# A change to a kernel

A Trainium2 kernel in raw Bass for eight cores. Each change is traced through the code before it is run; then its result is given, and at the end why.

## The inputs

From the reference program:

~~~python
D_MODEL = 1024
BATCH = 8
SEQ = 2048
DEPTH = 1
DEC_BATCH = 128
DEC_SEQ = 4
PAST_LEN = 16384
PAGE_SIZE = 128
D_MIX = D_MODEL
HEAD_DIM = 64
D_ATTN = D_MIX // 2
N_HEADS = D_ATTN // HEAD_DIM
N_KV_HEADS = 2
N_REP = N_HEADS // N_KV_HEADS
D_KV = N_KV_HEADS * HEAD_DIM
D_SSM = D_MIX - D_ATTN
SSM_GROUP = 16
N_SSM_GROUPS = D_SSM // SSM_GROUP
SSM_STATE = 64
WINDOW = 128
BLOCK = WINDOW
NUM_BUCKETS = 32
MAX_DISTANCE = 128
D_FF = 2816
D_IN = D_ATTN + 2 * D_KV + D_SSM
RMS_EPS = 1e-6
NEG_INF = -1e30
DT_MIN = 0.001
DT_MAX = 0.1
kernel_name = 'hymba_swa_sink_s5_macaron_step'
def setup_inputs(seed: int = 0) -> dict:
    key = jax.random.key(seed)
    ks = iter(jax.random.split(key, 40))
    f32 = jnp.float32
    def nrm(shape, scale):
        return jax.random.normal(next(ks), shape, f32) * scale
    w_buf = min(WINDOW, PAST_LEN)
    L, G, P, C = DEPTH, N_SSM_GROUPS, SSM_STATE, SSM_GROUP
    inp = {}
    inp['x_prompt'] = nrm((BATCH, SEQ, D_MODEL), 1.0)
    inp['x_sample'] = nrm((DEC_BATCH, DEC_SEQ, D_MODEL), 1.0)
    inp['cache_k'] = nrm((L, DEC_BATCH, w_buf, N_KV_HEADS, HEAD_DIM), 1.0)
    inp['cache_v'] = nrm((L, DEC_BATCH, w_buf, N_KV_HEADS, HEAD_DIM), 1.0)
    inp['state_ssm_re'] = nrm((L, DEC_BATCH, G, P), 0.3)
    inp['state_ssm_im'] = nrm((L, DEC_BATCH, G, P), 0.3)
    inp['rel_bias'] = nrm((NUM_BUCKETS, N_HEADS), 0.5)
    inp['ffn1_norm'] = 1.0 + nrm((L, D_MODEL), 0.01)
    inp['ffn1_w_gate'] = nrm((L, D_MODEL, D_FF), D_MODEL ** -0.5)
    inp['ffn1_w_up'] = nrm((L, D_MODEL, D_FF), D_MODEL ** -0.5)
    inp['ffn1_w_down'] = nrm((L, D_FF, D_MODEL), D_FF ** -0.5)
    inp['mix_norm'] = 1.0 + nrm((L, D_MODEL), 0.01)
    inp['w_in'] = nrm((L, D_MODEL, D_IN), D_MODEL ** -0.5)
    inp['sinks'] = nrm((L, N_HEADS), 0.5)
    inp['log_dt'] = jax.random.uniform(next(ks), (L, G), f32, math.log(DT_MIN), math.log(DT_MAX))
    inp['a_re'] = -0.5 + nrm((L, G, P), 0.01)
    inp['a_im'] = math.pi * jnp.arange(P, dtype=f32) + nrm((L, G, P), 0.01)
    inp['b_re'] = nrm((L, G, P, C), (2.0 * C) ** -0.5)
    inp['b_im'] = nrm((L, G, P, C), (2.0 * C) ** -0.5)
    inp['c_re'] = nrm((L, G, C, P), (2.0 * P) ** -0.5)
    inp['c_im'] = nrm((L, G, C, P), (2.0 * P) ** -0.5)
    inp['d_skip'] = nrm((L, D_SSM), 0.5)
    inp['w_glu'] = nrm((L, D_SSM, D_SSM), D_SSM ** -0.5)
    inp['b_glu'] = nrm((L, D_SSM), 0.01)
    inp['w_out'] = nrm((L, D_MIX, D_MODEL), D_MIX ** -0.5)
    inp['ffn2_norm'] = 1.0 + nrm((L, D_MODEL), 0.01)
    inp['ffn2_w_gate'] = nrm((L, D_MODEL, D_FF), D_MODEL ** -0.5)
    inp['ffn2_w_up'] = nrm((L, D_MODEL, D_FF), D_MODEL ** -0.5)
    inp['ffn2_w_down'] = nrm((L, D_FF, D_MODEL), D_FF ** -0.5)
    inp['final_norm'] = 1.0 + nrm((D_MODEL,), 0.01)
    return inp
~~~

## The kernel

This version passes the check below. Parts that the changes do not touch are left out, as marked.

~~~python
import contextlib
import numpy as np
import concourse.bass as bass
import concourse.mybir as mybir
from concourse.ap import AP as _AP
from concourse.bass_utils import run_bass_kernel_spmd
F32 = mybir.dt.float32
BF16 = mybir.dt.bfloat16
I32 = mybir.dt.int32
AF = mybir.ActivationFunctionType
ALU = mybir.AluOpType
NCORES = 8
D = 1024
KC = 8
DFF = 2816
NJ = 22
NJH = 11
# ... lines 18 to 22 left out
HALF = [[0, 1], [2, 3, 4]]
HBASE = [0, 1024]
HLEN = [1024, 1088]
HN = 256
# ... lines 27 to 30 left out
GELU_K = 1.0 / 0.044715
# ... lines 32 to 63 left out
    def add(self, name, step):
        sig = Sig(self.es.enter_context(self.nc.semaphore("s_" + name)), step)
        self.every.append(sig)
        return sig
    def dma(self, name):
        if name not in self.dmas:
            self.dmas[name] = self.add("d_" + name, 16)
        return self.dmas[name]
# ... lines 72 to 75 left out
    def matmul(self, *a, **k):
        return self
# ... lines 78 to 84 left out
    def wait_ge(self, sig, key):
        if self.counting:
            return
        v = sig.at[key]
        if self.upto.get(sig, 0) < v:
            self.upto[sig] = v
            self.e.wait_ge(sig.sem, v)
    def after(self, toks):
        for sig, key in toks:
            self.wait_ge(sig, key)
# ... lines 95 to 119 left out
class Mem:
# ... lines 121 to 129 left out
    def sb(self, name, shape, dt):
        return self.es.enter_context(self.nc.sbuf_tensor(name, list(shape), dt))
    def io(self):
# ... lines 133 to 162 left out
        self.din("cst_eye", [128, 32])
        self.din("x0", [128, 16, 2, 16])
# ... lines 165 to 170 stand in the diff
        self.xT = sb("xT_s", [128, KC * NT], F32)
        self.hA = sb("hA_s", [128, KC * 1024], BF16)
        self.hB = sb("hB_s", [128, KC * 1088], BF16)
        self.aT = sb("aT_s", [128, NJH * 1088], BF16)
        self.wf = [sb("wf%d" % i, [128, 2048], BF16) for i in range(3)]
# ... lines 176 to 181 stand in the diff
        self.phi2 = sb("phi2_s", [128, 16], I32)
        self.L4 = sb("L4_s", [128, 2, 16], F32)
        self.x0 = sb("x0_s", [128, 16, 2, 16], F32)
        self.XbS = sb("XbS_s", [128, 16, 2, 16], BF16)
        self.stp = sb("stp_s", [128, 16, 2], F32)
        self.stW = sb("stW_s", [128, 16, 2], F32)
        self.stI = sb("stI_s", [128, 2, 16], F32)
        self.turn = sb("turn_s", [128, 2, 16], F32)
        self.XbL = sb("XbL_s", [128, 16, 2], BF16)
        self.sgc = sb("sgc_s", [128, 2], F32)
        self.dsk = sb("dsk_s", [128, 4], F32)
        self.bgl = sb("bgl_s", [128, 4], F32)
        self.BT = sb("BT_s", [128, 2, 8, 128], BF16)
        self.ident = sb("ident_s", [128, 128], BF16)
        self.ones1 = sb("ones1_s", [128, 64], BF16)
        self.BTsc = sb("BTsc_s", [128, 2, 16, 4, 4], BF16)
        self.BTsn = sb("BTsn_s", [128, 4, 64], BF16)
        self.ES = sb("ES_s", [128, 4], F32)
        self.norms = sb("norms_s", [128, 4, KC], F32)
        self.ones = sb("ones_s", [128, 128], BF16)
        self.epst = sb("eps_s", [128, 1], F32)
        self.sgt = sb("sg_s", [128, 1024], F32)
        self.rtt = sb("rt_s", [128, 1024], F32)
        self.xbx = sb("xbx_s", [128, 520], BF16)
        self.ysmp = sb("ysmp_s", [128, 4, 64], BF16)
        self.ps = [self.es.enter_context(nc.psum_tensor("ps%d" % i, [128, 512], F32))[:] for i in range(6)]
# ... lines 208 to 213 left out
        self.rt = [self.rtt[:, 0:512], self.rtt[:, 512:1024]]
# ... lines 215 to 217 left out
        self.uS = [m[:, 1088 * (i + 1):1088 * (i + 2)].rearrange("p (s n) -> p s n", s=4) for i in range(4)]
# ... lines 219 to 222 left out
        self.hf = [self.hA[:, :], self.hB[:, :]]
        self.h3 = [self.hA[:, :].rearrange("p (k t) -> p k t", k=KC), self.hB[:, :].rearrange("p (k t) -> p k t", k=KC)]
# ... lines 225 to 233 left out
        for half in range(2):
# ... lines 235 to 238 left out
            self.Qb.append(v2(wf[:, 1536:2048]))
            self.Tb.append(v2(wf[:, 2048:2560]))
            self.Xb.append([v2(w[:, 5120 + 520 * i:5120 + 520 * i + 520]) for i in range(5)] + [v2(self.xbx[:, :])])
            self.gt.append(w[:, 0:4096].bitcast(F32).rearrange("p (o n) -> p o n", o=4))
# ... lines 243 to 248 stand in the diff
        self.jota = S[:, 0:256].bitcast(I32)
        self.ph = [S[:, 256 + 512 * i:768 + 512 * i].bitcast(I32).rearrange("p (b n) -> p b n", b=2) for i in range(2)]
# ... lines 251 to 292 left out
    def xpart(self, ap, ti, k0, nk, o=0, n=None):
# ... lines 294 to 296 left out
    def xs(self, kc, ti, o=0, n=None):
# ... lines 298 to 310 left out
def xtok(S, st, kc, ti, o=0):
# ... lines 312 to 314 left out
def sqtok(S, gi, kc, ti, o=0):
    return (S.sqd if gi == 0 and ti < 2 and kc % 2 else S.sqa), (gi, kc, ti, o)
class Plan:
    def __init__(self, S, pace):
        self.S = S
        self.pace = pace
        self.steps = []
        self.bank = [[] for _ in range(8)]
        self.sg = [[], []]
        self.rt = [[], []]
        self.hfree = [[], []]
# ... lines 326 to 329 left out
        for f, half in ((0, 0), (0, 1), (1, 0), (1, 1)):
# ... lines 331 to 340 left out
        self.mixed_end = None
        self.h_done = None
# ... lines 343 to 348 stand in the diff
    def wload(self, after=()):
        if self.nxt < len(self.items):
# ... lines 351 to 353 left out
            self.add('wload', m, ('ring', i), self.items[m], list(self.ring[i]) + list(after))
            self.ready.append((('ring', i), (self.S.dma('wf%d' % i), m)))
    def wload_spare(self, after):
        m = self.nxt
        self.nxt += 1
        self.add('wload', m, ('spare',), self.items[m], list(after))
# ... lines 360 to 369 left out
    def load_x(self, ti, k0, nk, after=()):
        self.add('x', ti, k0, nk, list(after))
        return self.S.dma("x%d%d" % (ti, k0)), 0
    def square(self, gi, kc, ti, eng='act', o=0, n=None):
# ... lines 374 to 378 left out
        for _ in self.norm_fin(gi, ti, bank):
            pass
    def norm_fin(self, gi, ti, bank, o=0, n=None):
        S = self.S
# ... lines 383 to 385 left out
        self.bank[bank] = [(S.ln, (gi, ti, o))]
# ... lines 387 to 392 left out
        for ti in HALF[1]:
# ... lines 394 to 396 left out
        for i, ti in enumerate(HALF[1]):
            yield from self.norm_fin(0, ti, 6 + i % 2)
    def final_gen(self, half):
        for i, ti in enumerate(HALF[half]):
            yield None
            yield from self.final_tile(ti, 6 + i % 2)
    def final_tile(self, ti, bank, o=0, n=None):
# ... lines 404 to 411 left out
    def ffn(self, f, half, pre=None, last=False):
        S = self.S
        tiles = HALF[half]
# ... lines 415 to 478 left out
    def down(self, f, half, h, c, ti, wt, b, o=0, n=None):
# ... lines 480 to 483 left out
        self.bank[b] = [(self.S.res, key)]
# ... lines 485 to 488 left out
        for k, (ti, o, n) in enumerate(((2, 0, 384), (3, 0, 384), (4, 0, 192), (4, 192, 128))):
# ... lines 490 to 506 left out
        S = self.S
# ... lines 508 to 554 left out
        fin.drain()
    def mixed(self, half, main):
        inp = Stream(self.inproj(half), 2.5)
# ... lines 558 to 563 stand in the diff
        for st, h, us in main:
            self.slot_no += 1
# ... lines 566 to 571 stand in the diff
                    att.drain()
                    self.no_y = False
# ... lines 574 to 581 left out
            if stage == ('g', 0):
                if not inp.done:
                    if n == 10:
                        inp.drain()
# ... lines 586 to 591 stand in the diff
                    att.pump(us)
                ssm.rate = 0.4
# ... lines 594 to 601 left out
    def setup_gen(self):
        S = self.S
        for label, cost in self.pace:
            if label == 'bias_pe':
                self.add('setup', label, self.bank[7])
                self.bank[7] = [(S.setd, 'fm1')]
            elif label == 'kin_pe0':
                self.add('setup', label, self.bank[7])
                self.bank[7] = [(S.setd, 'kin')]
# ... lines 611 to 617 left out
        S = self.S
# ... lines 619 to 626 left out
        self.hfree[1] = [(S.dma('tabo%d' % i), it) for i, it in ((0, 6), (1, 7), (2, 5))]
        self.tabs_out = list(self.hfree[1])
    def inproj(self, half):
        S = self.S
        tiles = HALF[half]
# ... lines 632 to 638 left out
        for i, ti in enumerate(tiles[:2]):
# ... lines 640 to 643 left out
        for _ in gs[0]:
            yield 2.0
        if len(tiles) > 2:
            g = self.norm_fin(1, tiles[2], 6)
            next(g)
# ... lines 649 to 659 left out
        for i, ti in enumerate(tiles):
            if i == 1:
                for g in gs[1:]:
                    for _ in g:
                        pass
# ... lines 665 to 670 stand in the diff
        for ti in tiles:
            group('k', 0, ti, S.kev)
# ... lines 673 to 679 left out
        for r in range(4):
            for ti in tiles:
# ... lines 682 to 684 left out
        self.hfree[half] = [t_last]
# ... lines 686 to 688 left out
        S = self.S
# ... lines 690 to 730 left out
    def step_post(self):
        for g in list(self.post):
            try:
                next(g)
# ... lines 735 to 738 left out
            self.post_slot = self.slot_no
            self.step_post()
# ... lines 741 to 760 stand in the diff
            for pl in range(4):
                xb[(4 * kt + pl) % 6] = [(S.y, (half, kt, 'x'))]
            yield from self.gelu(half, kt)
        def chain(pr):
            b = pr % 2
            self.add('chain', half, pr, 0, free)
# ... lines 767 to 827 left out
    def gelu(self, half, kt):
        S = self.S
        self.add('gelu', half, kt, 0, self.rt[0] + self.rt[1])
        self.ycount += 1
        yield
        self.add('gelu', half, kt, 1, ())
        yield
# ... lines 835 to 858 stand in the diff
        if half == 1:
            self.add('s_put')
            yield from self.sample_attention()
# ... lines 862 to 865 left out
        for ti in tiles:
# ... lines 867 to 873 left out
        t_g = (S.glu, (half, tiles[-1], 3))
        self.wm = [[t_g], [t_g]]
        self.hfree[half] = gfree + self.hfree[half] + ([(S.satt, 0)] if half == 1 else [])
# ... lines 877 to 905 left out
        for i, ti in enumerate(tiles):
# ... lines 907 to 915 left out
        S = self.S
# ... lines 917 to 932 left out
        self.bank[5] = [(S.sden, 0)]
        yield None
        self.add('s_att')
        self.rt[0] = [(S.satt, 0)]
        self.bank[4] = [(S.satt, 0)]
        yield None
class Program:
# ... lines 940 to 943 left out
        self.S = Signals(self.nc, self.es)
# ... lines 945 to 947 left out
    def build(self):
# ... lines 949 to 951 left out
        with self.nc.Block() as block:
            @block.sync
            def _(e):
                self.sync(Lane(e))
            @block.gpsimd
            def _(e):
                self.gpsimd(Lane(e))
            @block.tensor
            def _(e):
                self.tensor(Lane(e))
            @block.scalar
            def _(e):
                self.scalar(Lane(e))
            @block.vector
            def _(e):
# ... lines 967 to 969 left out
    def tensor(self, en):
        S, m, e = self.S, self.m, en.e
        ps = m.ps
        for step in self.plan.steps:
            kind, a = step[0], step[1:]
            if kind == 'ms':
                gi, ti, bank, o, n, rb, had, _ = a
                en.wait_ge(S.const, 'eps')
                en.after(had)
                for kc in range(KC):
                    en.wait_ge(*sqtok(S, gi, kc, ti, o))
                    mm = e.matmul(ps[bank][:, :n], m.ones[:], m.hs(kc, ti)[:, o:o + n], start=kc == 0, stop=kc == KC - 1)
                mm.then_inc(*S.ms((gi, ti, o)))
            elif kind == 'pair':
# ... lines 984 to 987 left out
                for u, kc in order:
                    for key, s, (buf, t_w), g_had, u_had, _ in parts:
# ... lines 990 to 997 left out
                        mm = e.matmul(ps[b][:, :n], w4[:, u, kc, :], m.hs(kc, ti), start=kc == 0, stop=kc == KC - 1)
                        if kc == KC - 1:
                            mm.then_inc(*(S.up if u else S.gate)(key))
            elif kind == 'down':
# ... lines 1002 to 1006 left out
                for jj in range(NJH):
                    en.wait_ge(S.prod, (f, half, h, jj, ti))
                    mm = e.matmul(ps[b][:, :n], w3[:, jj, :], m.as_(jj, ti)[:, o:o + n], start=jj == 0, stop=jj == NJH - 1)
                mm.then_inc(*S.down(key))
            elif kind == 'proj':
# ... lines 1012 to 1017 left out
                for kc in range(KC):
                    en.wait_ge(S.row, (1, ti, kc, 0))
                    mm = e.matmul(ps[b][:, :n], w[:, kc, :], m.hs(kc, ti), start=kc == 0, stop=kc == KC - 1)
                mm.then_inc(*S.proj(key))
            elif kind == 'vproj':
# ... lines 1023 to 1028 left out
                for kc in range(KC):
                    en.wait_ge(S.row, (1, BLK_TILE[blk], kc, 0))
                    mm = e.matmul(ps[b][0:n, c0:256], m.h3[half][:, kc, l0:l0 + n], m.wkv[:, kc, c0:256], start=kc == 0, stop=kc == KC - 1)
                mm.then_inc(*S.vproj(blk))
            elif kind == 'score':
                half, n, kb, ty, sl, had, _ = a
# ... lines 1035 to 1037 left out
                en.wait_ge(S.setd, 'tables')
# ... lines 1039 to 1045 left out
                for g in range(2):
                    gs = slice(64 * g, 64 * g + 64)
                    e.matmul(ps[2 + g], m.kT[gs, kb * 128:(kb + 1) * 128], m.q[gs, :, q0:q0 + 128],
                             start=False, stop=True).then_inc(*S.score((n, kb, g)))
            elif kind == 'pv':
# ... lines 1051 to 1054 left out
                for g in range(2):
                    gs = slice(64 * g, 64 * g + 64)
# ... lines 1057 to 1060 left out
                en.wait_ge(S.setd, 'ones1')
                for g in range(2):
                    gs = slice(64 * g, 64 * g + 64)
                    mm = e.matmul(ps[7][gs, :], m.ones1[:, :], m.pT[sl + g], start=first, stop=last)
# ... lines 1065 to 1085 stand in the diff
                    for r in range(2):
                        for pl in range(4):
                            pr = 4 * kt + pl
                            mm = e.matmul(m.psY[32 * pl:32 * pl + 32, l, :], m.CpR[:, pr, l, r, :], m.Xb[half][pr % 6][:, r, 0:HN],
                                          start=l % 2 == 0 and r == 0, stop=False, skip_group_check=True)
                mm.then_inc(*S.y((half, kt, 'x')))
                for l in range(4):
                    for s in range(l + 1):
                        mm = e.matmul(m.psY[:, l, :], m.Kin[:, kt, l - s, :], m.uS[kt][:, s, 0:HN], start=False, stop=s == l, skip_group_check=True)
# ... lines 1095 to 1132 stand in the diff
                for r in range(4):
                    en.wait_ge(S.qev, (1, 'q', r, 4))
                for g in range(2):
                    gs = slice(64 * g, 64 * g + 64)
                    en.after(had[g])
                    e.matmul(ps[4 + g][:, 0:256], m.ident[:], m.BTsc[:, g].rearrange("p b r t -> p (b r t)"), start=True, stop=False)
                    for b in range(16):
                        mm = e.matmul(ps[4 + g][:, 16 * b:16 * b + 16], m.cKT[gs, b, :], m.q[gs, :, 1024 + 4 * b:1028 + 4 * b],
                                      start=False, stop=b == 15)
                    mm.then_inc(*S.ssc(('c', g)))
            elif kind == 's_sn':
                had, _ = a
                for g in range(2):
                    gs = slice(64 * g, 64 * g + 64)
# ... lines 1147 to 1151 left out
            elif kind == 's_pv':
                o_had, d_had, _ = a
# ... lines 1154 to 1158 left out
                for g in range(2):
# ... lines 1160 to 1164 left out
                    mm = e.matmul(ps[5][gs, 0:256], m.ones1[:, :], m.pT[g][:, 0:256], start=False, stop=True)
                mm.then_inc(*S.ssv(0))
            elif kind == 'glu':
                half, ti, had, _ = a
# ... lines 1169 to 1173 left out
                for oc in range(4):
                    en.after(had[oc])
                    for kt in range(4):
                        mm = e.matmul(ps[4 + oc][:, :n], m.wglu[:, kt, oc * 128:(oc + 1) * 128], m.yS[kt][:, l0:l0 + n], start=kt == 0, stop=kt == 3)
                    mm.then_inc(*S.glu((half, ti, oc)))
            elif kind == 'outp':
                key, half, (buf, t_w), b, had = a
                _, c, ti, _ = key
# ... lines 1182 to 1191 left out
                for i in range(8):
# ... lines 1193 to 1195 left out
                    mm = e.matmul(ps[b][:, :n], w3[:, i, :], rhs, start=i == 0, stop=i == 7)
                mm.then_inc(*S.outp(key))
            elif kind == 'setup':
# ... lines 1199 to 1203 left out
                elif label in ('kin_pe0', 'kin_pe1', 'kin_pe2', 'kin_pe3'):
# ... lines 1205 to 1207 left out
                    en.wait_ge(S.setd, 'blm')
                    for tau in range(4):
                        for r in range(2):
                            for pl in range(4):
                                mm = e.matmul(kp[32 * pl:32 * pl + 32, 4 * kt + tau, :], m.BLm[:, 4 * kt + pl, tau, r, :, :].rearrange("p g c -> p (g c)"),
                                              m.C0m[:, 4 * kt + pl, r, :, :].rearrange("p g c -> p (g c)"), start=r == 0, stop=r == 1)
                    mm.then_inc(*S.kin(kt))
    def scalar(self, en):
        S, m, e = self.S, self.m, en.e
        ps = m.ps
        for step in self.plan.steps:
            kind, a = step[0], step[1:]
            if kind == 'start':
                en.wait_ge(S.const, 'eps')
                e.activation(out=m.rtt[:, 0:1], in_=m.epst[:, 0:1], func=AF.Ln).then_inc(*S.warm(0))
            elif kind == 'sq':
# ... lines 1224 to 1228 left out
                e.activation(out=m.hs(kc, ti)[:, o:o + n], in_=m.xs(kc, ti, o, n), func=AF.Square).then_inc(*S.sqa((gi, kc, ti, o)))
            elif kind == 'ms':
                gi, ti, bank, o, n, rb, _, rt_had = a
                rt = m.rt[rb]
                en.wait_ge(S.ms, (gi, ti, o))
                en.after(rt_had)
                e.activation(out=rt[:, :n], in_=ps[bank][:, :n], func=AF.Ln, bias=m.epst[:, 0:1], scale=1.0).then_inc(*S.ln((gi, ti, o)))
                en.wait_ge(S.ln, (gi, ti, o))
                e.activation(out=rt[:, :n], in_=rt[:, :n], func=AF.Exp, scale=-0.5).then_inc(*S.rstd((gi, ti, o)))
# ... lines 1238 to 1243 left out
            elif kind == 'proj':
                key, b, _ = a
# ... lines 1246 to 1248 left out
                if what == 'u':
                    en.wait_ge(S.proj, key)
                    e.activation(out=m.uS[i][:, :, l0 // 4:(l0 + n) // 4], in_=ps[b][:, :n].rearrange("p (n s) -> p s n", s=4),
                                 func=AF.Copy).then_inc(*S.uev(key))
# ... lines 1253 to 1255 left out
            elif kind == 'vproj':
                half, blk, b, _ = a
# ... lines 1258 to 1263 left out
            elif kind == 'score':
                half, n, kb, ty, sl, _, p_had = a
# ... lines 1266 to 1269 left out
            elif kind == 'att':
                half, n, rb, _ = a
                en.wait_ge(S.den, n)
                e.activation(out=m.rt[rb], in_=m.rt[rb], func=AF.Ln).then_inc(*S.lnd(n))
                en.wait_ge(S.lnd, n)
                e.activation(out=m.rt[rb], in_=m.rt[rb], func=AF.Exp, scale=-1.0).then_inc(*S.rden(n))
            elif kind == 'gelu':
                half, kt, i, rt_had = a
                if i == 0:
                    en.wait_ge(S.y, (half, kt, 'y'))
                    en.after(rt_had)
                    e.activation(out=m.G, in_=m.psY, func=AF.Square).then_inc(*S.gsq((half, kt)))
                elif i == 1:
# ... lines 1283 to 1292 stand in the diff
                    e.activation(out=m.rtt[:, 0:256], in_=m.rtt[:, 0:256], func=AF.Tanh, scale=GELU_S).then_inc(*S.sgtanh(0))
            elif kind == 's_sc':
                _, sg_had = a
# ... lines 1296 to 1299 left out
            elif kind == 's_sn':
                _, sg_had = a
# ... lines 1302 to 1306 left out
            elif kind == 's_pv':
                rt = m.rt[0]
                en.wait_ge(S.sden, 0)
                e.activation(out=rt[:, 0:256], in_=rt[:, 0:256], func=AF.Ln).then_inc(*S.slnd(0))
                en.wait_ge(S.slnd, 0)
                e.activation(out=rt[:, 0:256], in_=rt[:, 0:256], func=AF.Exp, scale=-1.0).then_inc(*S.srden(0))
            elif kind == 'glu':
                half, ti, _, g_had = a
# ... lines 1315 to 1320 left out
            elif kind == 'setup':
                label, _ = a
                if label in ('p_dt', 'c_dt'):
# ... lines 1324 to 1326 left out
                    else:
                        en.wait_ge(S.setd, 'tables')
                    e.activation(out=L['dt'], in_=L['dt'], func=AF.Exp).then_inc(*S.seta(label))
                elif label in ('p_mag', 'c_mag'):
                    L = m.LP if label == 'p_mag' else m.LC
                    en.wait_ge(S.setd, label[0] + '_xi')
# ... lines 1333 to 1335 left out
                elif label in ('p_s1', 'c_s1'):
                    L = m.LP if label == 'p_s1' else m.LC
                    en.wait_ge(S.setd, label[0] + '_fr')
# ... lines 1339 to 1344 left out
            elif kind == 'sine':
# ... lines 1346 to 1354 left out
                elif i == 2:
                    en.wait_ge(S.sine, (it, 'h'))
                    e.activation(out=out[:, :, 0, :], in_=out[:, :, 0, :], func=AF.Square).then_inc(*S.sine((it, 'q')))
# ... lines 1358 to 1360 left out
            elif kind == 'turn':
# ... lines 1362 to 1366 left out
                e.activation(out=tb[:, 0, :], in_=tb[:, 0, :], func=AF.Square).then_inc(*S.sine(('t', 'q')))
                en.wait_ge(S.sine, ('t', 'q'))
                e.activation(out=tb[:, 0, :], in_=tb[:, 0, :], func=AF.Copy, scale=-2.0, bias=1.0).then_inc(*S.sine(('t', 'c')))
    def vector(self, en):
        S, m, e = self.S, self.m, en.e
        ps = m.ps
        mul, add, sub = ALU.mult, ALU.add, ALU.subtract
        setup = self.setup_dve(en)
        for step in self.plan.steps:
# ... lines 1376 to 1389 left out
            elif kind == 'row':
# ... lines 1391 to 1395 left out
                e.scalar_tensor_tensor(out=x if gi == 3 else m.hs(kc, ti)[:, o:o + n], in0=x, scalar=m.norms[:, gi, kc:kc + 1],
                                       in1=m.rt[rb][:, :n], op0=mul, op1=mul).then_inc(*S.row((gi, ti, kc, o)))
# ... lines 1398 to 1404 left out
            elif kind == 'down':
                key, _, _, b, n, _ = a
# ... lines 1407 to 1411 left out
            elif kind == 'outp':
                key, _, _, b, _ = a
                _, c, ti, _ = key
# ... lines 1415 to 1419 left out
            elif kind == 'proj':
                key, b, _ = a
# ... lines 1422 to 1426 left out
            elif kind == 'vproj':
                half, blk, b, _ = a
# ... lines 1429 to 1431 left out
            elif kind == 'att':
                half, n, rb, rt_had = a
# ... lines 1434 to 1436 left out
                en.wait_ge(S.setd, 'es')
                en.after(rt_had)
                e.tensor_tensor(out=v(m.rt[rb]), in0=v(ps[7]), in1=m.ES[:].unsqueeze(2).to_broadcast([128, 4, 128]), op=add).then_inc(*S.den(n))
                en.wait_ge(S.rden, n)
                e.tensor_tensor(out=m.q[:, :, q0:q0 + 128], in0=v(ps[6]), in1=v(m.rt[rb]), op=mul).then_inc(*S.attn(n))
            elif kind == 'x_zero':
                free, = a
# ... lines 1444 to 1446 left out
            elif kind == 'chain':
# ... lines 1448 to 1479 left out
                elif i == 7:
                    en.wait_ge(S.ssm, (half, pr, 'c'))
                    en.after(had)
                    e.tensor_tensor(out=x[:, 0, 1:HN + 1], in0=P[:, 0, :], in1=W[:, 1, :], op=sub).then_inc(*S.ssm((half, pr, 'x')))
                    e.tensor_tensor(out=x[:, 1, 1:HN + 1], in0=P[:, 1, :], in1=W[:, 0, :], op=add).then_inc(*S.ssm((half, pr, 'y')))
                elif half == 0:
                    e.tensor_copy(out=m.stW[:, pr, :], in_=Q[:, :, HN - 1]).then_inc(*S.ssm((half, pr, 'w')))
                    en.wait_ge(S.ssm, (half, pr, 'y'))
                    e.tensor_copy(out=m.XbL[:, pr, :], in_=x[:, :, HN]).then_inc(*S.ssm((half, pr, 'l')))
                else:
                    e.tensor_tensor(out=m.stp[:, pr, 0:1], in0=P[:, 0, HN - 1:HN], in1=W[:, 1, HN - 1:HN], op=sub).then_inc(*S.ssm((half, pr, 'e')))
                    e.tensor_tensor(out=m.stp[:, pr, 1:2], in0=P[:, 1, HN - 1:HN], in1=W[:, 0, HN - 1:HN], op=add).then_inc(*S.ssm((half, pr, 'f')))
# ... lines 1492 to 1507 left out
            elif kind == 'gelu':
                half, kt, i, _ = a
                if i == 1:
                    en.wait_ge(S.gsq, (half, kt))
                    e.scalar_tensor_tensor(out=m.G, in0=m.G, scalar=GELU_K, in1=m.psY, op0=add, op1=mul).then_inc(*S.gpoly((half, kt)))
                elif i == 2:
                    p = lambda ap: ap.rearrange("p l n -> p n l")
                    en.wait_ge(S.gtanh, (half, kt))
                    if half == 1 and kt == 0:
# ... lines 1517 to 1527 stand in the diff
                L4i = m.L4[:, 1, :].unsqueeze(2).to_broadcast([128, 16, 16])
                en.after(free)
# ... lines 1530 to 1533 left out
            elif kind == 's_add':
                q = m.sq4
                en.wait_ge(S.sst, 3)
                e.tensor_tensor(out=q[0], in0=q[0], in1=q[1], op=sub).then_inc(*S.sst(4))
# ... lines 1538 to 1558 stand in the diff
                                               scalar=1.0, in1=ys[:, kt].rearrange("p l b -> p b l"), op0=add, op1=mul).then_inc(*S.sgel(kt))
            elif kind == 's_put':
                en.wait_ge(S.gel, (1, 3))
                en.wait_ge(S.sgel, 3)
                for kt in range(4):
                    e.tensor_copy(out=m.yS[kt][:, 1024:1088], in_=m.ysmp[:, kt, :]).then_inc(*S.sput(kt))
            elif kind == 's_pv':
                rt_had = a[2]
                v4 = lambda ap: ap.rearrange("p (b r t) -> p b r t", b=16, r=4)
                en.wait_ge(S.ssv, 0)
                en.wait_ge(S.setd, 'es')
                en.after(rt_had)
                e.tensor_tensor(out=v4(m.rt[0][:, 0:256]), in0=v4(ps[5][:, 0:256]),
                                in1=m.ES[:].unsqueeze(1).unsqueeze(3).to_broadcast([128, 16, 4, 4]), op=add).then_inc(*S.sden(0))
            elif kind == 's_att':
                v4 = lambda ap: ap.rearrange("p (b r t) -> p b r t", b=16, r=4)
                en.wait_ge(S.srden, 0)
                e.tensor_tensor(out=m.q[:, :, 1024:1088].rearrange("p r (b t) -> p b r t", t=4), in0=v4(ps[4][:, 0:256]),
                                in1=v4(m.rt[0][:, 0:256]), op=mul).then_inc(*S.satt(0))
# ... lines 1578 to 1584 left out
    def setup_dve(self, en):
        S, m, e = self.S, self.m, en.e
        mul, add, sub = ALU.mult, ALU.add, ALU.subtract
        at = [0]
        def done(ins, key=None):
            at[0] = at[0] + 1 if key is None else at[0]
            last[0] = (S.setd, at[0] if key is None else key)
            ins.then_inc(*S.setd(last[0][1]))
# ... lines 1593 to 1810 left out
        for kt in range(4):
# ... lines 1812 to 1815 left out
        for kt in range(4):
            stt(m.KPd[:, kt, :], m.eye, m.dsk[:, kt:kt + 1], kp[:, 4 * kt, :], mul, add)
            yield None, c
        for pl in range(4):
# ... lines 1820 to 1824 left out
    def gpsimd(self, en):
        S, m, e = self.S, self.m, en.e
        d = m.dram
        for step in self.plan.steps:
# ... lines 1829 to 1859 left out
            elif kind == 'setup_in':
                e.dma_start(out=m.ident[:], in_=d["cst_ident"]).then_inc(*S.dma('id')(0))
                e.memset(m.CpR[:], 0.0).then_inc(*S.clear('cpr'))
                e.memset(m.Kin[:], 0.0).then_inc(*S.clear('kin'))
                e.memset(m.C0m, 0.0).then_inc(*S.clear('c0'))
            elif kind == 'setup':
                if a[0] == 'blm_clear':
                    en.wait_ge(S.setd, 'bz')
                    e.memset(m.BLm, 0.0).then_inc(*S.clear('blm'))
            elif kind == 'phase_first':
                e.iota(m.jota, pattern=[[1, HN]], base=0, channel_multiplier=0).then_inc(*S.phase('j'))
                e.iota(m.j16, pattern=[[0, 16]], base=HN, channel_multiplier=0).then_inc(*S.phase('h'))
                en.wait_ge(S.phase, 'h')
                en.wait_ge(S.setd, 'phi')
                e.tensor_tensor(out=m.p16, in0=m.j16, in1=m.phi2[:], op=ALU.mult).then_inc(*S.phase('turn'))
            elif kind == 'phase':
                it, = a
                en.wait_ge(S.phase, 'j')
                en.wait_ge(S.setd, 'phi')
                if it >= 2:
                    en.wait_ge(S.sine, (it - 2, 'h'))
                e.tensor_tensor(out=m.ph[it % 2], in0=m.jota.unsqueeze(1).to_broadcast([128, 2, HN]),
                                in1=m.phi2[:, 2 * it:2 * it + 2].unsqueeze(2).to_broadcast([128, 2, HN]), op=ALU.mult).then_inc(*S.phase(it))
    def sync(self, en):
        S, m, e = self.S, self.m, en.e
        d = m.dram
        outs = []
        for step in self.plan.steps:
# ... lines 1888 to 1896 left out
            elif kind == 'setup_in':
                loads = [(m.pm_in, d["ssm_pm"]), (m.msk, d["cst_m3"]), (m.eye, d["cst_eye"]), (m.dsk[:], d["dskip"]),
                         (m.bgl[:], d["bglu"]), (m.x0[:], d["x0"]), (m.cm_in, d["ssm_cm"]), (m.bcm, d["b_cm"]), (m.bpm, d["b_pm"]),
                         (m.cpm, d["c_pm"]), (m.rb_s, d["rel_bias"]), (m.oh_s, d["cst_oh"]),
                         (m.blk_s[0:64, :], d["cst_blk"]), (m.blk_s[64:128, :], d["cst_blk"]),
                         (m.sk_s[0:64, :], d["sinks"][0:1, 0:4].to_broadcast([64, 4])),
                         (m.sk_s[64:128, :], d["sinks"][0:1, 4:8].to_broadcast([64, 4]))]
# ... lines 1904 to 1910 stand in the diff
                    en.wait_ge(S.dma('scr'), 0)
                    e.dma_start(out=m.stage, in_=_AP(t, 0, [[1, 128], [256, 16], [1, 128]])).then_inc(*S.dma('tp')(0))
# ... lines 1913 to 1919 left out
                    en.wait_ge(S.sine, (it, 'c'))
                    e.dma_start(out=m.tabd[it], in_=m.tabout[it % 3]).then_inc(*S.dma('tabo%d' % (it % 3))(it))
# ... lines 1922 to 1927 stand in the diff
                e.dma_start(out=m.tab[half][pr % 2], in_=m.tabd[pr // 2][:, pr % 2, :, :]).then_inc(*S.dma('tab%d%d' % (half, pr % 2))(pr))
            elif kind == 'kv_out':
# ... lines 1930 to 1934 left out
                for b in range(16):
                    e.dma_start(out=d["ks"][b, 124:128, :], in_=kv[4 * b:4 * b + 4, 256:384]).then_inc(*S.dma('kvo')(2 + 2 * b))
# ... lines 1937 to 1943 stand in the diff
                en.wait_ge(S.ssm, (1, 15, 'l'))
                e.dma_start(out=d["st_p"], in_=m.stp[:]).then_inc(*S.dma('st_p')(0))
# ... lines 1946 to 1960 left out
def _layout(inputs):
# ... lines 1962 to 2017 left out
    for c in range(NCORES):
# ... lines 2019 to 2027 left out
        x0 = np.stack([sre[16 * c:16 * c + 16], sim[16 * c:16 * c + 16]], 0)
# ... lines 2029 to 2036 left out
def kernel(**inputs):
# ... lines 2038 to 2042 left out
    ys = np.zeros((128, 4, D), np.float32)
# ... lines 2044 to 2062 left out
~~~

## The check

Each version is built for the chip and then run in the instruction-level simulator with its race detector on. The run must end, and the outputs must be finite and agree with the reference within bounds. A version can fail by a data race, a semaphore race, a deadlock, NaN or inf, wrong values, a read of memory that it has not written, or a refusal by the build. The simulator fills memory that was never written with NaN and refuses most reads of bytes that still belong to an earlier tile.

## Change 1, to the kernel above

~~~diff
--- before.py
+++ after.py
@@ -165,6 +165,8 @@
         self.dout("st_p", [128, 16, 2])
         self.dout("st_s", [128, 16, 2, 16])
         self.scr = self.nc.dram_tensor("scr_f", [8, 2, 256], F32).ap()
+        self.bzd = self.nc.dram_tensor("scr_bz", [4, 32, 4, 4, 256], BF16).ap()
+        self.ud = self.nc.dram_tensor("scr_u", [2, 4, 4, 32, 4, 272], BF16).ap()
         self.tabd = self.nc.dram_tensor("scr_tab", [8, 128, 2, 2, HN], F32).ap()
     def alloc(self):
         sb, nc = self.sb, self.nc
@@ -176,6 +178,8 @@
         self.wm = sb("wm_s", [128, 2048], BF16)
         self.mix = sb("mix_s", [128, 14080], BF16)
         self.BzR = sb("BzR_s", [128, 4, 4, 2, 2, 64], BF16)
+        self.BzU = self.BzR[:].rearrange("p a b r g q -> p (a b r g q)").rearrange("p (k l r n) -> p k l r n", k=4, l=4, r=2)
+        self.ux = sb("ux_s", [128, 4, 272], BF16)
         self.CpR = sb("CpR_s", [128, 16, 4, 2, 32], BF16)
         self.Kin = sb("Kin_s", [128, 4, 4, 128], BF16)
         self.rho4 = sb("rho4_s", [128, 16], F32)
@@ -243,6 +247,7 @@
             self.wo_own.append([w[:, (7 - c) * HLEN[half]:(7 - c) * HLEN[half] + 1024] for c in range(2)])
         wB = self.hB[:, 0:5120].bitcast(F32)
         self.sq4 = [wB[:, 1024 + 256 * i:1280 + 256 * i].rearrange("p (a b) -> p a b", a=16) for i in range(4)]
+        self.uxs = self.hB[:, 7720:7976].rearrange("p (k l b) -> p k l b", k=4, l=4)
         self.cKT = self.hB[:, 4096:6144].rearrange("p (b n) -> p b n", n=128)
         self.cV = self.hB[:, 6144:8192].rearrange("p (b n) -> p b n", n=128)
         S = self.hB[:, :].bitcast(F32)
@@ -343,6 +348,7 @@
         self.a_done = None
         self.w_own = {}
         self.tabs_on = False
+        self.ux_had = []
         self.main()
     def add(self, *step):
         self.steps.append(step)
@@ -558,6 +564,7 @@
         ssm = Stream(self.ssm(half), 0.85)
         att = Stream(self.attention(half), 1.0)
         tail = Stream(self.mix_tail(half), 1.0)
+        samp = self.ssm_sample() if half else iter(())
         stage = None
         n = 0
         self.no_y = False
@@ -566,6 +573,8 @@
             if (st, h) != stage:
                 if stage == ('g', 0):
                     inp.drain()
+                    for _ in samp:
+                        pass
                     self.flush_post()
                     self.no_y = True
                 elif stage == ('d', 0):
@@ -586,6 +595,7 @@
                     else:
                         inp.pump(us)
                 else:
+                    next(samp, None)
                     ssm.pump(us)
             elif stage == ('d', 0):
                 if us > 1.0:
@@ -665,6 +675,8 @@
                 bk = [4, 5, 6, 7]
             for kt in range(4):
                 t_last = group('u', kt, ti, S.uev)
+                if ti == tiles[-1]:
+                    self.add('u_out', half, kt)
                 yield 1.75 * TT[ti][1] / 512.0
         for i in range(2):
             self.add('win', half, 'q%d' % (2 + i), [t_last])
@@ -741,20 +753,23 @@
     def ssm(self, half):
         S = self.S
         free = list(self.hfree[half])
+        self.add('u_in', half, 0, self.ux_had)
         tab = [list(free), list(free)]
         xb = [list(free) for _ in range(6)]
         self.add('tab', half, 0, tab[0] + self.tabs_out)
         self.add('tab', half, 1, tab[1] + self.tabs_out)
         if half == 0:
             self.add('x_zero', free)
-        else:
-            yield from self.ssm_sample(free)
         z_done = set()
         def emit_z(k):
             kt = k // 2
             pls = (2 * (k % 2), 2 * (k % 2) + 1)
             self.add('z', half, kt, pls, [self.bank[4 + pl % 2] for pl in pls])
             z_done.update(4 * kt + pl for pl in pls)
+            if k % 2:
+                self.ux_had = [(S.z, (half, 4 * kt + 3))]
+                if kt < 3:
+                    self.add('u_in', half, kt + 1, self.ux_had)
         def y_gen(kt):
             yield
             self.add('y', half, kt, self.bank[6] + self.bank[7])
@@ -835,24 +850,26 @@
         self.add('gelu', half, kt, 2, ())
         self.bank[6] = self.bank[7] = [(S.gel, (half, kt))]
         self.rt = [[(S.gel, (half, kt))], [(S.gel, (half, kt))]]
-    def ssm_sample(self, free):
+    def ssm_sample(self):
         S = self.S
-        self.add('s_z', [self.bank[4 + pl] for pl in range(4)])
-        yield 0.5
+        free = list(self.hfree[1])
+        self.add('us_in', free)
+        yield
         self.add('s_rot', free)
-        yield None
+        yield
+        self.add('s_z', self.bank[6])
+        yield
         self.add('s_add')
-        for pl in range(4):
-            self.bank[4 + pl] = [(S.supd, 2 * pl + 1)]
-        yield None
-        self.add('s_y', self.bank[6], self.rt[0])
-        yield None
+        self.bank[6] = [(S.supd, 1)]
+        yield
+        for kt in range(4):
+            self.add('s_y', kt, self.bank[7], self.rt[0])
+            yield
         self.add('s_gelu', 0)
-        yield None
+        yield
         self.add('s_gelu', 1)
-        self.bank[6] = [(S.sgel, 3)]
+        self.bank[7] = [(S.sgel, 3)]
         self.rt[0] = [(S.sgel, 3)]
-        yield 0.6
     def mix_tail(self, half):
         S = self.S
         tiles = HALF[half]
@@ -1065,21 +1082,20 @@
                 mm.then_inc(*S.pv((n, kb)))
             elif kind == 'z':
                 half, kt, pls, had = a
+                en.wait_ge(S.dma('bzi'), (3, 3))
+                en.wait_ge(S.dma('ux'), (half, kt, 3))
+                for toks in had:
+                    en.after(toks)
+                for pl in pls:
+                    for r in range(2):
+                        mm = e.matmul(ps[4 + pl % 2][:, HN * r:HN * r + HN], m.BzU[:, kt, pl, r, :], m.ux[:, pl, 0:HN],
+                                      start=r == 0, stop=True, skip_group_check=True)
+                    mm.then_inc(*S.z((half, 4 * kt + pl)))
+            elif kind == 'y':
+                half, kt, had = a
                 en.wait_ge(S.setd, 'kin')
                 for ti in HALF[half]:
                     en.wait_ge(S.uev, (half, 'u', kt, ti))
-                for toks in had:
-                    en.after(toks)
-                for s in range(4):
-                    for r in range(2):
-                        for pl in pls:
-                            rows = slice(32 * pl, 32 * pl + 32)
-                            mm = e.matmul(ps[4 + pl % 2][:, HN * r:HN * r + HN], m.BzR[rows, kt, s, r, :, :].rearrange("p g q -> p (g q)"),
-                                          m.uS[kt][rows, s, 0:HN], start=s == 0 and r == 0, stop=s == 3, skip_group_check=True)
-                            if s == 3 and r == 1:
-                                mm.then_inc(*S.z((half, 4 * kt + pl)))
-            elif kind == 'y':
-                half, kt, had = a
                 en.wait_ge(S.ssm, (half, 4 * kt + 3, 'l'))
                 en.after(had)
                 for l in range(4):
@@ -1095,38 +1111,34 @@
                 mm.then_inc(*S.y((half, kt, 'y')))
             elif kind == 's_z':
                 had, = a
+                en.wait_ge(S.dma('bzi'), (3, 3))
+                en.wait_ge(S.dma('uxs'), (3, 3))
+                en.after(had)
+                for kt in range(4):
+                    for pl in range(4):
+                        for r in range(2):
+                            o = 128 * kt + 32 * pl + 16 * r
+                            mm = e.matmul(ps[6][:, o:o + 16], m.BzU[:, kt, pl, r, :], m.uxs[:, kt, pl, :],
+                                          start=o == 0, stop=True, skip_group_check=True)
+                mm.then_inc(*S.sz(0))
+            elif kind == 's_y':
+                kt, had, _ = a
+                ys = ps[7][:, 0:256].rearrange("p (k l b) -> p k l b", k=4, l=4)
                 en.wait_ge(S.setd, 'kin')
-                for kt in range(4):
-                    en.wait_ge(S.uev, (1, 'u', kt, 4))
-                for toks in had:
-                    en.after(toks)
-                for kt in range(4):
-                    for r in range(2):
-                        for s in range(4):
-                            for pl in range(4):
-                                rows = slice(32 * pl, 32 * pl + 32)
-                                o = 32 * kt + 16 * r
-                                mm = e.matmul(ps[4 + pl][:, o:o + 16], m.BzR[rows, kt, s, r, :, :].rearrange("p g q -> p (g q)"),
-                                              m.uS[kt][rows, s, HN:HN + 16], start=s == 0, stop=s == 3)
-                                if s == 3 and r == 1 and kt == 3:
-                                    mm.then_inc(*S.sz(pl))
-            elif kind == 's_y':
-                had, _ = a
-                ys = ps[6][:, 0:256].rearrange("p (k l b) -> p k l b", k=4, l=4)
+                en.wait_ge(S.uev, (1, 'u', kt, 4))
                 en.wait_ge(S.sxb, 0)
                 en.after(had)
-                for kt in range(4):
-                    for l in range(4):
-                        for r in range(2):
-                            for pl in range(4):
-                                e.matmul(ys[32 * pl:32 * pl + 32, kt, l, :], m.CpR[:, 4 * kt + pl, l, r, :], m.XbS[:, 4 * kt + pl, r, :],
-                                         start=kt == 0 and l == 0 and r == 0, stop=False, skip_group_check=True)
-                for kt in range(4):
-                    for l in range(4):
-                        for s in range(l + 1):
-                            mm = e.matmul(ys[:, kt, l, :], m.Kin[:, kt, l - s, :], m.uS[kt][:, s, HN:HN + 16],
-                                          start=False, stop=s == l, skip_group_check=True)
-                mm.then_inc(*S.sy(0))
+                for l in range(4):
+                    for r in range(2):
+                        for pl in range(4):
+                            e.matmul(ys[32 * pl:32 * pl + 32, kt, l, :], m.CpR[:, 4 * kt + pl, l, r, :], m.XbS[:, 4 * kt + pl, r, :],
+                                     start=kt == 0 and l == 0 and r == 0, stop=False, skip_group_check=True)
+                for l in range(4):
+                    for s in range(l + 1):
+                        mm = e.matmul(ys[:, kt, l, :], m.Kin[:, kt, l - s, :], m.uS[kt][:, s, HN:HN + 16],
+                                      start=False, stop=s == l, skip_group_check=True)
+                if kt == 3:
+                    mm.then_inc(*S.sy(0))
             elif kind == 's_sc':
                 had, _ = a
                 en.wait_ge(S.dma('ckt'), 0)
@@ -1283,10 +1295,12 @@
                     en.wait_ge(S.gpoly, (half, kt))
                     e.activation(out=m.G, in_=m.G, func=AF.Tanh, scale=GELU_S).then_inc(*S.gtanh((half, kt)))
             elif kind == 's_y':
-                _, rt_had = a
+                kt, _, rt_had = a
+                if kt < 3:
+                    continue
                 en.wait_ge(S.sy, 0)
                 en.after(rt_had)
-                e.activation(out=m.rtt[:, 0:256], in_=ps[6][:, 0:256], func=AF.Square).then_inc(*S.sgsq(0))
+                e.activation(out=m.rtt[:, 0:256], in_=ps[7][:, 0:256], func=AF.Square).then_inc(*S.sgsq(0))
             elif kind == 's_gelu':
                 if a[0] == 0:
                     en.wait_ge(S.sgpoly, 0)
@@ -1517,11 +1531,10 @@
                         en.wait_ge(S.dma('kvo'), 33)
                     e.scalar_tensor_tensor(out=m.yS[kt][:, 0:1024].rearrange("p (n l) -> p n l", l=4), in0=p(m.G), scalar=1.0, in1=p(m.psY),
                                            op0=add, op1=mul).then_inc(*S.gel((half, kt)))
-            elif kind == 's_z':
+            elif kind == 's_rot':
+                free, = a
                 en.wait_ge(S.dma('ssm_in'), 15)
                 e.tensor_copy(out=m.XbS[:], in_=m.x0[:]).then_inc(*S.sxb(0))
-            elif kind == 's_rot':
-                free, = a
                 q = m.sq4
                 x0r, x0i = m.x0[:, :, 0, :], m.x0[:, :, 1, :]
                 L4r = m.L4[:, 0, :].unsqueeze(2).to_broadcast([128, 16, 16])
@@ -1538,21 +1551,18 @@
                 e.tensor_tensor(out=q[2], in0=q[2], in1=q[3], op=add).then_inc(*S.sst(5))
                 en.wait_ge(S.sst, 5)
                 en.wait_ge(S.sxb, 0)
-                xv = m.x0[:].rearrange("p (k l) r b -> p k l r b", l=4)
-                qv = [c.rearrange("p (k l) b -> p k l b", l=4) for c in q]
-                for pl in range(4):
-                    zv = ps[4 + pl][:, 0:128].rearrange("p (k r b) -> p k r b", k=4, r=2)
-                    en.wait_ge(S.sz, pl)
-                    e.tensor_tensor(out=xv[:, :, pl, 0, :], in0=zv[:, :, 0, :], in1=qv[0][:, :, pl, :], op=add).then_inc(*S.supd(2 * pl))
-                    e.tensor_tensor(out=xv[:, :, pl, 1, :], in0=zv[:, :, 1, :], in1=qv[2][:, :, pl, :], op=add).then_inc(*S.supd(2 * pl + 1))
+                en.wait_ge(S.sz, 0)
+                zv = ps[6].rearrange("p (a r b) -> p a r b", a=16, r=2)
+                e.tensor_tensor(out=m.x0[:, :, 0, :], in0=zv[:, :, 0, :], in1=q[0], op=add).then_inc(*S.supd(0))
+                e.tensor_tensor(out=m.x0[:, :, 1, :], in0=zv[:, :, 1, :], in1=q[2], op=add).then_inc(*S.supd(1))
             elif kind == 's_gelu':
                 g = m.rtt[:, 0:256]
                 if a[0] == 0:
                     en.wait_ge(S.sgsq, 0)
-                    e.scalar_tensor_tensor(out=g, in0=g, scalar=GELU_K, in1=ps[6][:, 0:256], op0=add, op1=mul).then_inc(*S.sgpoly(0))
+                    e.scalar_tensor_tensor(out=g, in0=g, scalar=GELU_K, in1=ps[7][:, 0:256], op0=add, op1=mul).then_inc(*S.sgpoly(0))
                 else:
                     gv = g.rearrange("p (k l b) -> p k l b", k=4, l=4)
-                    ys = ps[6][:, 0:256].rearrange("p (k l b) -> p k l b", k=4, l=4)
+                    ys = ps[7][:, 0:256].rearrange("p (k l b) -> p k l b", k=4, l=4)
                     en.wait_ge(S.sgtanh, 0)
                     for kt in range(4):
                         e.scalar_tensor_tensor(out=m.ysmp[:, kt, :].rearrange("p (b l) -> p b l", l=4), in0=gv[:, kt].rearrange("p l b -> p b l"),
@@ -1904,7 +1914,16 @@
                 for i, (dst, src) in enumerate(loads):
                     e.dma_start(out=dst, in_=src).then_inc(*S.dma('ssm_in')(i))
             elif kind == 'setup':
-                if a[0] == 'bias_dma':
+                if a[0] == 'blm_clear':
+                    en.wait_ge(S.setd, 'bz')
+                    e.dma_start(out=m.bzd.rearrange("l c k s n -> (l c) k s n"), in_=m.BzR[:].rearrange("p k s r g q -> p k s (r g q)")).then_inc(*S.dma('bzo')(0))
+                elif a[0] == 'kin_pe0':
+                    en.wait_ge(S.dma('bzo'), 0)
+                    for s in range(4):
+                        for pl in range(4):
+                            e.dma_start(out=m.BzU[32 * s:32 * s + 32, :, pl].rearrange("p k r n -> p k (r n)"),
+                                        in_=m.bzd[pl, :, :, s, :]).then_inc(*S.dma('bzi')((s, pl)))
+                elif a[0] == 'bias_dma':
                     t = m.scr.tensor
                     en.wait_ge(S.setd, 'fm1')
                     e.dma_start(out=m.scr, in_=m.fmask).then_inc(*S.dma('scr')(0))
@@ -1922,6 +1941,25 @@
             elif kind == 'turn':
                 for i, it in ((0, 6), (1, 7), (2, 5)):
                     en.wait_ge(S.dma('tabo%d' % i), it)
+            elif kind == 'u_out':
+                half, kt = a
+                for ti in HALF[half]:
+                    en.wait_ge(S.uev, (half, 'u', kt, ti))
+                e.dma_start(out=m.ud[half, kt].rearrange("l c s n -> (l c) s n"), in_=m.uS[kt]).then_inc(*S.dma('uo%d' % kt)(half))
+            elif kind == 'u_in':
+                half, kt, had = a
+                en.wait_ge(S.dma('uo%d' % kt), half)
+                en.after(had)
+                for s in range(4):
+                    e.dma_start(out=m.ux[32 * s:32 * s + 32], in_=m.ud[half, kt, :, :, s, :].rearrange("l c n -> c l n")).then_inc(*S.dma('ux')((half, kt, s)))
+            elif kind == 'us_in':
+                had, = a
+                en.after(had)
+                for kt in range(4):
+                    en.wait_ge(S.dma('uo%d' % kt), 1)
+                    for s in range(4):
+                        e.dma_start(out=m.uxs[32 * s:32 * s + 32, kt],
+                                    in_=m.ud[1, kt, :, :, s, HN:HN + 16].rearrange("l c b -> c l b")).then_inc(*S.dma('uxs')((kt, s)))
             elif kind == 'tab':
                 half, pr, had = a
                 en.after(had)
@@ -1937,7 +1975,7 @@
                     e.dma_start(out=d["vs"][b, 124:128, :], in_=kv[4 * b:4 * b + 4, 384:512]).then_inc(*S.dma('kvo')(3 + 2 * b))
                 outs.append((S.dma('kvo'), 33))
             elif kind == 's_add':
-                en.wait_ge(S.supd, 7)
+                en.wait_ge(S.supd, 1)
                 e.dma_start(out=d["st_s"], in_=m.x0[:]).then_inc(*S.dma('st_s')(0))
                 outs.append((S.dma('st_s'), 0))
             elif kind == 'st_out':
~~~

### Trace

1. The hunks in order.
- DRAM scratch `bzd` [4,32,4,4,256] and `ud` [2,4,4,32,4,272] is added.
- `BzU` is a second view of `BzR`; `ux` [128,4,272] BF16 is a new SBUF buffer.
- `uxs` is `hB[:, 7720:7976]`.
- `ux_had` is added; `samp` becomes a separate generator in `mixed`, stepped beside `ssm.pump`.
- `inproj` emits `u_out`; `ssm` emits `u_in`; `ssm_sample` is no longer run inside `ssm`.
- `ssm_sample` now goes us_in, s_rot, s_z (bank 6), s_add, four s_y (bank 7), two s_gelu.
- PE `z`, `y`, `s_z` and `s_y` are rewritten; ACT and DVE follow to bank 7 or 6.
- `setup` on sync adds `bzo` and 16 `bzi` DMAs; sync also gains `u_out`, `u_in` and `us_in`; the `supd` wait goes from 7 to 1.

2. Shapes of the repack. `BzR` has 4·4·2·2·64 = 4096 columns and `BzU` has 4·4·2·128 = 4096. `bzd[pl,:,:,s,:]` is [32,4,256], and `BzU[32s:32s+32,:,pl]` flattened is [32,4,256]. Row 32s+c of (kt,pl) therefore holds old row 32pl+c of (kt,s). `ux` row 32s+c, slice l, holds `uS[kt]` row 32l+c at s. One K=128 contraction over (s,c) replaces four K=32 sums, so the mathematics agrees.

3. `BzR` overwritten in place. `bzo` waits for `(S.setd, 'bz')`, and `bzi` waits for `S.dma('bzo')` 0, so the read precedes the rewrite. The 16 `bzi` increments total 256, and `z` waits on the last key, (3,3). The full total cannot be reached by a partial set. Whether setup reads `BzR` after 'bz' lies in left-out lines; nothing printed does.

4. `ux` semaphore. Each `u_in` starts four DMAs, 64 counts. `u_in` kt+1 waits for `(S.z, (half, 4*kt+3))`, and that matmul came after a wait on `('ux', (half, kt, 3))`. No later increment can fill an earlier count. For half 1, kt 0, `ux_had` is z(0,15). The same wait protects the overwrite of `ux`. Closed.

5. `uo` and reuse of `uS`. `u_out` waits for every `uev` of its kt. Half 1 overwrites `uS[kt]` after PE projections. PE had earlier waited for `ux` of half 0, whose DMA was issued after sync waited for `uo`. The chain closes the write after read.

6. Does `u_out` read unwritten bytes in half 0? `uS[kt]` is [128,4,272], and half 0 writes `l0//4:(l0+n)//4`, columns 0 to 255. Columns 256:272 are copied too, whatever they hold. `z` reads only `m.ux[:, pl, 0:HN]`, and `us_in` takes `ud[1,...]`, so they never reach a result. Whether setup filled that part of `mix` is in left-out lines; this remains a possible complaint, not a shown one.

7. PSUM bits. In `z`, r=0 has `start=True`, clearing the bank's bits; r=1 at columns 256:512 finds them clear and overwrites, as the Trainium skill's PSUM page says. In `s_z` only o=0 starts; the other 31 slices lie on fresh columns. In `s_y`, kt=0, l=0, r=0 starts once per 32-row quadrant; kt 1 to 3 find clear bits. All sound, provided nothing else starts in that bank in between.

8. `uxs` against its neighbours. The five `Xb` slices end at 5120+5·520 = 7720, so `uxs` begins exactly after them. `cV` covers 6144:8192 and `wo_own` c=0 covers 7616:8640, but both also overlap `Xb` and belong to later stages, behind PE work following `s_z`. The printed offsets avoid the running chain. Their load waits are left out.

9. What runs between the new samp steps? Formerly `yield from self.ssm_sample(free)` finished before any chain of half 1. Now a slot does `next(samp, None)` and then `ssm.pump(us)`. Slot 1 adds us_in and some ssm; slot 2 adds s_rot and some ssm; slot 3 adds s_z and some ssm; slot 4 adds s_add. Ssm work thus sits between s_rot and s_add in DVE order, whenever `inp` ends before the stage does.

10. Does that matter for `sq4`? `sq4[i]` is F32 columns 1024+256i to 1280+256i of `hB[:, 0:5120]`, so `sq4[2]` and `sq4[3]` are 1536:2048. `self.Qb.append(v2(wf[:, 1536:2048]))` names the same F32 columns of the half's buffer; `Tb` at 2048:2560 ends at BF16 column 5120, where `Xb` begins. The line defining `wf` is left out, but these offsets fit the half's h buffer, which is `hB` for half 1. `Qb` then is exactly `sq4[2]` and `sq4[3]`.

11. Following the values: s_rot leaves products in q[0..3]. A chain that reaches its Q write before s_add replaces q[2] and q[3]. Then `q[2] = q[2] + q[3]` sums chain data, and `x0[:, :, 1, :] = zv + q[2]` gives a wrong `st_s`. In reverse, the write of q[2] can spoil the chain's Q, on which `stW` depends. `s_add` waits for `S.sst`, `S.sxb` and `S.sz` only; no token ties the chain to it.

12. Are there enough slots? `inp` has rate 2.5, and its projections cost about ten groups of 1.75·1088/512 ≈ 3.7, or 37, plus the norms. Two tiles of a gate/up pair are 32 matmuls, near 6.9 µs by the skill's 216 ns isolated gap. That is about 17 units over two slots, one per tile, so `inp` would end around slot 8, before the `n == 10` drain. Several slots of interleaving remain, at about 2.9 units of ssm each. `Stream.pump` and the chain costs are left out, so this is an estimate. If only the drain at the stage's end ran samp, the alias would be harmless.

13. Banks 6 and 7 under the same interleaving. `bank[6]` changes only at s_add and `bank[7]` only after s_gelu 1. A `y` emitted meanwhile would start both banks with `self.bank[6] + self.bank[7]` still old. `no_y` is False in this stage. `y` needs four chains first, so this may or may not occur; it is a second exposure of the same kind.

14. The remaining waits. `S.supd` 1 is now the last key. `s_y` waits for `sxb`, whose copy moved to s_rot, emitted earlier. ACT skips kt<3, and `S.sy(0)` fires at kt 3. New sync waits refer to earlier plan steps, so no cycle shows.

15. Weighing. The repack, its counts and its PSUM bits hold. The sample generator has lost its exclusive window, while `sq4` still shares bytes with the chain's `Q`. On the estimated pace a chain writes there between s_rot and s_add, so finite but wrong state values are the likeliest result. A race report on the same bytes is next, then the half-0 columns. A pass would need samp to run wholly in the stage drain.

Verdict before the run: it gives wrong values (chance of passing: 40 in 100).

### Result

The version produced NaN or inf.

~~~text
NonfiniteError: mix_s has 7 nan elements, 0.005026424632352941%
~~~

## Why change 1 failed

Another version passed the same check. Against the failing version (the hunks that bear on the fault; 3 others are left out):

~~~diff
--- before.py
+++ after.py
@@ -1943,15 +1946,16 @@
                     en.wait_ge(S.dma('tabo%d' % i), it)
             elif kind == 'u_out':
                 half, kt = a
+                n = HLEN[half] // 4
                 for ti in HALF[half]:
                     en.wait_ge(S.uev, (half, 'u', kt, ti))
-                e.dma_start(out=m.ud[half, kt].rearrange("l c s n -> (l c) s n"), in_=m.uS[kt]).then_inc(*S.dma('uo%d' % kt)(half))
+                e.dma_start(out=m.ud[half, kt, :, :, :, 0:n].rearrange("l c s n -> (l c) s n"), in_=m.uS[kt][:, :, 0:n]).then_inc(*S.dma('uo%d' % kt)(half))
             elif kind == 'u_in':
                 half, kt, had = a
                 en.wait_ge(S.dma('uo%d' % kt), half)
                 en.after(had)
                 for s in range(4):
-                    e.dma_start(out=m.ux[32 * s:32 * s + 32], in_=m.ud[half, kt, :, :, s, :].rearrange("l c n -> c l n")).then_inc(*S.dma('ux')((half, kt, s)))
+                    e.dma_start(out=m.ux[32 * s:32 * s + 32, :, 0:HN], in_=m.ud[half, kt, :, :, s, 0:HN].rearrange("l c n -> c l n")).then_inc(*S.dma('ux')((half, kt, s)))
             elif kind == 'us_in':
                 had, = a
                 en.after(had)
~~~

The message names `mix_s`, and 7 divided by 0.005026424632352941 % is 139264 = 128·4·272, exactly one `uS[kt]`. The read is therefore the half-0 `u_out` DMA, `e.dma_start(out=m.ud[half, kt]..., in_=m.uS[kt])`. The message does not name the kt.

In half 0 the evacuation `m.uS[i][:, :, l0 // 4:(l0 + n) // 4]` fills only columns 0 to 255 of each s. Columns 256:272, 128·4·16 = 8192 elements, keep earlier bytes. The 7 NaN point, likely, to setup data of another dtype read as BF16. In half 1, 1088/4 = 272 columns are written.

The message names the buffer and not the instruction; that NaN in this DMA's source stopped the run rests on the element count and on the repair. The repair's `n = HLEN[half] // 4` and the two `0:n` slices end that read. Its `0:HN` in `u_in` keeps the next copy from fetching the `ud` columns now left unwritten. This cures the stray read, not just the report.

By the code a chip would lose nothing: `z` reads `m.ux[:, pl, 0:HN]` and `us_in` reads `m.ud[1, ...]`, so the stray columns reach no result.

The trace in hindsight. Step 6 found the right read but played it down, and step 15 ranked it third: "they never reach a result" and "a possible complaint, not a shown one". It assumed that only consumed bytes matter. The check lists NaN as a failure in itself, and `in_=m.uS[kt]` takes all 272 columns where half 0 writes 256. That was enough to rank it first: unwritten columns hold NaN, leftover bytes of another dtype may, and half 0 runs before any half-1 sample step.

Step 15 put the `sq4` overlap first. The arithmetic of step 10 holds (F32 1536:2048 is both `sq4[2:4]` and `Qb`, given that `wf` is half 1's `hB`), but the run stopped earlier, so its effect is not run. Step 11 errs in one detail: `stW` is copied from `Q` only under `elif half == 0`, so the sample steps, which run in half 1, could not spoil it that way. The passing version removes the overlap, in hunks left out above: `sq4` moves to `hB[:, 5640:7688]`, under `Xb` slots 1 to 4, and those slots wait for `(S.supd, 1)`.

Step 13's bank exposure has no changed line in the passing version, which passed; no run shows it as a fault.

To carry over. When a change adds a DMA that copies a whole buffer, compare the copied extent with what each pass has written, the shorter half included. The simulator can reject NaN in the source even where no later instruction uses those columns.
